# A change to a kernel

A Trainium2 kernel in raw Bass. Each change is traced through the code before it is run; then its result is given, and at the end why.

## The inputs

From the reference program:

~~~python
D_MODEL = 2048
BATCH = 1
SEQ = 256
DEPTH = 1
N_ATTN_HEADS = 8
HEAD_DIM = 128
ATTN_WIDTH = N_ATTN_HEADS * HEAD_DIM
POOL_WIDTH = D_MODEL - ATTN_WIDTH
POOL_WINDOWS = (2, 4, 8, 16)
N_POOL_GROUPS = len(POOL_WINDOWS)
POOL_GROUP_DIM = POOL_WIDTH // N_POOL_GROUPS
MIX_WIDTH = ATTN_WIDTH + POOL_WIDTH
IN_PROJ_WIDTH = 3 * ATTN_WIDTH + POOL_WIDTH
MOBA_BLOCK = 256
MOBA_TOPK = 3
Q_CHUNK = 32
ROT_DIM = HEAD_DIM // 4
ROPE_THETA = 500000.0
D_FF = 5632
EPS = 1e-6
NEG_INF = -1e30
MAX_POS_OFFSET = 1024
kernel_name = "hymba_moba_pool_macaron_layer"
_drawn_inputs = setup_inputs
def setup_inputs(seed: int = 0) -> dict:
    key = jax.random.key(seed)
    ks = jax.random.split(key, 20)
    f32 = jnp.float32
    def normal(k, shape, fan_in):
        return jax.random.normal(k, shape, f32) * (fan_in ** -0.5)
    def gain(k, shape):
        return 1.0 + 0.02 * jax.random.normal(k, shape, f32)
    x = jax.random.normal(ks[0], (BATCH, SEQ, D_MODEL), f32)
    offsets = jax.random.randint(ks[1], (BATCH, 1), 0, MAX_POS_OFFSET, dtype=jnp.int32)
    positions = (jnp.arange(SEQ, dtype=jnp.int32)[None, :] + offsets).astype(jnp.int32)
    return {
        "x": x,
        "positions": positions,
        "norm_ffn1": gain(ks[2], (DEPTH, D_MODEL)),
        "w1_gate": normal(ks[3], (DEPTH, D_MODEL, D_FF), D_MODEL),
        "w1_up": normal(ks[4], (DEPTH, D_MODEL, D_FF), D_MODEL),
        "w1_down": normal(ks[5], (DEPTH, D_FF, D_MODEL), D_FF),
        "norm_mix": gain(ks[6], (DEPTH, D_MODEL)),
        "w_in": normal(ks[7], (DEPTH, D_MODEL, IN_PROJ_WIDTH), D_MODEL),
        "pool_w": normal(ks[8], (DEPTH, N_POOL_GROUPS, POOL_GROUP_DIM, POOL_GROUP_DIM), POOL_GROUP_DIM),
        "pool_scale": 1.0 + 0.1 * jax.random.normal(ks[9], (DEPTH, POOL_WIDTH), f32),
        "w_out": normal(ks[10], (DEPTH, MIX_WIDTH, D_MODEL), MIX_WIDTH),
        "norm_ffn2": gain(ks[11], (DEPTH, D_MODEL)),
        "w2_gate": normal(ks[12], (DEPTH, D_MODEL, D_FF), D_MODEL),
        "w2_up": normal(ks[13], (DEPTH, D_MODEL, D_FF), D_MODEL),
        "w2_down": normal(ks[14], (DEPTH, D_FF, D_MODEL), D_FF),
        "norm_final": gain(ks[15], (D_MODEL,)),
    }
def setup_inputs(seed=0):
    import zlib
    import numpy as np
    out = dict(_drawn_inputs(seed))
    spreads = {}
    factors = {'norm_ffn1': 6.471, 'norm_mix': 5.027, 'norm_ffn2': 8.0, 'norm_final': 2.747}
    for name, (base, spread) in spreads.items():
        noise = np.random.default_rng([zlib.crc32(name.encode()), seed]).standard_normal(out[name].shape)
        drawn = base * np.exp(spread * noise) if base else spread * noise
        out[name] = __import__('jax').numpy.asarray(drawn.astype(out[name].dtype))
    for name, factor in factors.items():
        out[name] = (out[name] * factor).astype(out[name].dtype)
    return out
~~~

## The kernel

This version passes the check below. Parts that the changes do not touch are left out, as marked.

~~~python
from contextlib import ExitStack
import numpy as np
import concourse.bass as bass
from concourse import mybir
F32 = mybir.dt.float32
F32R = mybir.dt.float32r
I32 = mybir.dt.int32
ALU = mybir.AluOpType
ACT = mybir.ActivationFunctionType
AX_X = mybir.AxisListType.X
P = 128
D = 2048
S = 256
# ... lines 14 to 25 left out
FT = FF // P
SB = 4
QCOLS = SB * P
GATE_SBS = FF // QCOLS
# ... lines 30 to 56 left out
GATE_PIECES = (GATE_SBS - FAST_SBS) * 2 * SB_PIECES + FAST_SBS * FAST_PIECES
# ... lines 58 to 79 left out
DOWN_COUNT = tuple(len(pieces) for pieces in DOWN_PIECES)
# ... lines 81 to 147 left out
SQ = 32
# ... lines 149 to 162 left out
def layer_kernel(nc, x, positions, norm_ffn1, w1_gate, w1_up, w1_down, norm_mix, w_in, pool_w,
                 pool_scale, w_out, norm_ffn2, w2_gate, w2_up, w2_down, norm_final,
                 c_ident, c_mask, c_ratio, c_freq, out):
    with ExitStack() as ctx:
# ... lines 167 to 195 left out
        turned = at("turned", [P, 2 * SB, SB, SQ], F32, h_at + (FT - SB) * 2 * S * 4)
        squared = at("squared", [P, SB, 2 * SB, SQ], F32, h_at + (FT - 2) * 2 * S * 4)
        last_turned = at("last_turned", [P, 2 * SB, SB, SQ], F32, act_at)
# ... lines 199 to 204 left out
        last_block = at("last_block", [P, SB, S], F32, h_at + (FT - SB) * 2 * S * 4)
        x_block = at("x_block", [P, SB, S], F32, act_at + 12 * 2 * S * 4)
# ... lines 207 to 212 left out
        mix_lo = at("mix_lo", [P, GROUPS, 2, 2 * P], F32R, h_at + (KT + SB) * 2 * S * 4)
        pooled = at("pooled", [P, 2 * GROUPS, 2 * S], F32R, act_at + SB * 2 * S * 4)
# ... lines 215 to 218 left out
        rope_tmp = at("rope_tmp", [P, 2, SB, ROT], F32, pool_at)
# ... lines 220 to 287 left out
        h_turned = sem("h_turned")
        h_hi_ready = sem("h_hi_ready")
        h_ready = sem("h_ready")
# ... lines 291 to 343 left out
        ffns = [
            dict(gate=w1_gate, up=w1_up, down=w1_down, turn=0, first=0, sb=0, norm=0,
                 added=0, fast=0),
            dict(gate=w2_gate, up=w2_up, down=w2_down, turn=FFN_TURNS + MID_TURNS,
                 first=MID_FIRST + MID_PIECES, sb=GATE_SBS, norm=2, added=4 * ROW_BLOCKS,
# ... lines 349 to 353 left out
        def merges_of(f, i):
            return f["sb"] + i
# ... lines 356 to 370 left out
        def net(f):
            return f["sb"] // GATE_SBS
# ... lines 373 to 396 left out
        def _(sp):
# ... lines 398 to 458 left out
            def load_down(f):
                first = f["first"] + GATE_PIECES
                for c, (nb, kc) in enumerate(DOWN_CHUNKS[net(f)]):
                    if c == 1:
                        sp.wait_ge(lo_ready, first - 1)
                    if c in RESTORE_AT:
                        if c == RESTORE_AT[0]:
                            sp.wait_ge(product_ready, f["sb"] + GATE_SBS)
# ... lines 467 to 488 left out
            for f in ffns:
# ... lines 490 to 497 left out
                if f["turn"] == 0:
                    for c in range(4 * MID_TURNS):
                        sb, kc = c // 4, c % 4
# ... lines 501 to 505 left out
                        else:
                            load_wide(w_out, W0_ORDER[kc], (sb - 8) * QCOLS, MID_FIRST, c)
# ... lines 508 to 517 left out
        def _(pe):
# ... lines 519 to 661 left out
            def fast_gate_up(f, i, shift):
                first, fi = fast_first(f, i), f["sb"] + i
                pe.wait_ge(silu_ready, fi)
                for p, name in enumerate(ORDER):
# ... lines 666 to 668 left out
                    if name == "U6":
                        pe.wait_ge(product_ready, fi)
# ... lines 671 to 701 left out
            def down(f):
                first, sb, count = f["first"] + GATE_PIECES, f["sb"] + GATE_SBS, DOWN_COUNT[net(f)]
                chunks, pieces, begun = DOWN_CHUNKS[net(f)], DOWN_PIECES[net(f)], set()
                pe.wait_ge(silu_ready, sb)
                for p, (c, part) in enumerate(pieces):
                    nb, kc = chunks[c]
                    if nb == 0:
                        pe.wait_ge(h_ready, f["sb"] + kc + 1)
                    if nb == "unit" and kc == 0 and part == "F2":
                        pe.wait_ge(product_ready, sb)
# ... lines 712 to 858 left out
        def _(act_e):
# ... lines 860 to 917 left out
            def round_h(n, k, src):
                act_e.wait_ge(h_turned, EXCHANGED * (n + 1))
                act_e.activation(h[:, bass.ds(k, SB), 0:S].rearrange("p k (m j) -> p k m j", j=SQ),
                                 src[:, :, :, :].rearrange("p m k j -> p k m j"),
                                 ACT.Copy).then_inc(h_hi_ready, 1)
# ... lines 923 to 958 left out
                round_forms(f)
                silu(f["first"], f, True)
            def round_forms(f):
                act_e.wait_ge(raw_forms_ready, 2 * (f["fast"] // FAST_SBS + 1))
                act_e.activation(forms[:, 0, :, :, :], raw_forms[:, :, :, :],
                                 ACT.Copy).then_inc(forms_hi_ready, 1)
            def round_fast(turn, first, nth, p, shift):
                name = ORDER[p]
                act_e.wait_ge(piece_used, first + p - SPLIT_SLOTS + 1)
                if name in SUM_FOR:
                    act_e.wait_ge(summed, len(SUMS) * nth + SUMS.index(SUM_FOR[name]) + 1)
                elif name == "T3":
                    act_e.wait_ge(t3_landed, 16 * (nth + 1))
                else:
                    chunk = CHUNK_OF[name][0]
                    act_e.wait_ge(raw_landed[raw_slot(chunk, shift)],
                                  (turn + (2 if chunk in SECOND else 1)) * 16)
                act_e.activation(fast_split(w_hi, p, shift), fast_raw(name, shift),
                                 ACT.Copy).then_inc(hi_ready, 1)
            def copy_p1(first, fi):
                act_e.wait_ge(piece_used, first + ORDER.index("B1") + 1)
                act_e.wait_ge(product_ready, fi)
                act_e.activation(folds[:, 1, :], banks[:, P1_BANK, :],
                                 ACT.Copy).then_inc(p1_copied, 1)
            def silu_fast(merges):
                act_e.wait_ge(folded, merges + 1)
                for t in range(2):
                    ins = act_e.activation(gu[:, t, :], gu[:, t, :], ACT.Silu,
                                           scale=r_col[:, t:t + 1])
                ins.then_inc(silu_ready, 1)
            def fast_gate_up(f, i, shift):
                turn, first, fi = f["turn"] + 2 * i, fast_first(f, i), f["sb"] + i
                nth = f["fast"] + i - 1
                for p, name in enumerate(ORDER):
                    round_fast(turn, first, nth, p, shift)
                    if name == COPY_P1_AT:
                        copy_p1(first, fi)
                    if name == ROUND_FAST_AT:
                        round_h(fi - 1, SB * i - SB, turned)
                silu_fast(merges_of(f, i))
            def round_down(turn, f, first, p):
                c, part = DOWN_PIECES[net(f)][p]
                act_e.wait_ge(raw_landed[c % RAW_SLOTS], (turn + c // RAW_SLOTS + 1) * 16)
                act_e.wait_ge(piece_used, first + p - SPLIT_SLOTS + 1)
                if part in ("F1", "F3"):
                    act_e.wait_ge(row_summed, 4 * unit_count(f, *DOWN_CHUNKS[net(f)][c])
                                  + (2 if part == "F1" else 4))
                act_e.activation(down_split(w_hi, f, p), down_raw(f, p),
                                 ACT.Copy).then_inc(hi_ready, 1)
            def round_row_forms(f, n):
                act_e.wait_ge(raw_row_forms_ready, len(ROW_FORMS_AT) * net(f) + n + 1)
                act_e.activation(row_forms[:, 0, :, 2 * n:2 * n + 2, :], raw_row_forms[:, :, :, :],
                                 ACT.Copy).then_inc(row_forms_hi_ready, 1)
            def copy_row_p1(f, first, second):
                last = (1 + 3 * UNITS, 24 + 2 * UNITS)[second]
                act_e.wait_ge(piece_used, first + DOWN_PIECES[net(f)].index((last, "F0")) + 1)
                if second:
                    act_e.wait_ge(block_squared, 2 * ROW_BLOCKS * 3 + 4)
                else:
                    act_e.wait_ge(raw_row_forms_ready, len(ROW_FORMS_AT) * (net(f) + 1))
                act_e.activation(gu[:, 0, :], banks[:, P1_BANK, :],
                                 ACT.Copy).then_inc(row_p1_copied, 1)
            def down(f):
                turn, first = f["turn"] + GATE_TURNS, f["first"] + GATE_PIECES
                sb = f["sb"] + GATE_SBS
                for p in range(DOWN_COUNT[net(f)]):
                    round_down(turn, f, first, p)
                    if p - 2 in ROW_FORMS_AT:
                        round_row_forms(f, ROW_FORMS_AT.index(p - 2))
                    if p == ROW_LAST_H_AT:
                        round_h(sb - 1, FT - SB, last_turned)
                    if p == ROW_P1_AT[0]:
                        copy_row_p1(f, first, 0)
                    if f["turn"] and p == ROW_P1_AT[1]:
                        copy_row_p1(f, first, 1)
                    if f["turn"] and p == 19:
                        act_e.wait_ge(ones_ready, 1)
                        act_e.activation(col_tmp[:, 1, :], ones[:, 0:2],
                                         ACT.Sqrt).then_inc(sqrt_loaded, 1)
                    if f["turn"] == 0 and p in BLOCK_FEEDS:
                        act_e.wait_ge(gains_ready, 2)
                        feed_block(1, BLOCK_FEEDS.index(p))
                    if p in BLOCK_SQUARES[net(f)]:
                        nb = BLOCK_SQUARES[net(f)].index(p)
                        act_e.wait_ge(block_added, f["added"] + 2 * nb + 2)
                        act_e.wait_ge(row_folded, 8 * (folds_before(f, nb == 2 and net(f)) + 1))
                        square_block(f["norm"] + 1, nb)
            def last_rows(t):
                if t == 0:
                    act_e.wait_ge(block_squared, 2 * ROW_BLOCKS * 4 - 2)
                for n, cols in enumerate(LAST_HALVES):
                    act_e.wait_ge(last_added, 2 * t + n + 1)
                    act_e.activation(gu[:, t, n * S:(n + 1) * S], xr[:, t, cols], ACT.Square,
                                     accum_out=block_sums[:, t, ROW_BLOCKS - 1 + n:ROW_BLOCKS + n])\
                         .then_inc(last_squared, 1)
                act_e.wait_ge(sqrt_loaded, 1)
                act_e.wait_ge(last_squared, 2 * t + 2)
                act_e.wait_ge(sum_begun, 2 + t)
                act_e.activation(col_tmp[:, 0, t:t + 1], block_sums[:, t, ROW_BLOCKS:], ACT.Sqrt,
                                 bias=early_sum[:, t:t + 1]).then_inc(roots_ready, 1)
                act_e.wait_ge(r_ready, 4 + t)
                act_e.wait_ge(block_gained, 2 * ROW_BLOCKS - 2)
                for cols in SCALED_BY_ACT:
                    act_e.activation(out_rows[:, t, cols], out_rows[:, t, cols], ACT.Copy,
                                     scale=r_col[:, t:t + 1]).then_inc(row_scaled_act, 1)
            def middle():
                for p in range(MID_PIECES):
                    round_piece(MID_TURN, MID_FIRST, p)
                    if p == 4:
                        for dst, src in (
                            (pool_w_sb[:, :, :, :], pool_w.rearrange("g (c p) d -> p g c d", p=P)),
                            (mask[:, 0:P], c_mask[:, 0:P]),
                            (mask[:, P:3 * P], c_mask[:, S:2 * S]),
                            (ratio[:, :, :], c_ratio.rearrange("p (g t) -> p g t", g=GROUPS)),
                            (freq[:, :, :], c_freq.rearrange("(o a) r -> o a r", o=1)
                             .broadcast_to((P, 2, ROT))),
                            (pos[:, 0:1], positions[:, 0:P].rearrange("o (p a) -> (o p) a", a=1)),
                            (pos[:, 1:2], positions[:, P:S].rearrange("o (p a) -> (o p) a", a=1)),
                        ):
                            act_e.dma_start(dst, src).then_inc(mixconst_landed, 16)
                    if p == LAST_FEED_AT:
                        feed_block(1, 3, last_block)
                    if p == SQUARE_AT:
                        act_e.wait_ge(block_added, 2 * ROW_BLOCKS)
                        square_block(1, 3)
                    if p == 10:
                        square_roots(1)
                        act_e.wait_ge(trig_step, TRIG_STEPS)
                        act_e.activation(sin[:, :, :], trig[:, 1, :, :], ACT.Sin).then_inc(sines_ready, 1)
                        act_e.activation(cos[:, :, :], trig[:, 2, :, :], ACT.Sin).then_inc(sines_ready, 1)
                    for s in range(4):
                        if p == ROW_ENDS[QK_BLOCKS[s]] + 3:
                            scale_rows(s)
                    if p in (ROW_ENDS[V0] + 3, ROW_ENDS[V1] + 3):
                        vb = 0 if p == ROW_ENDS[V0] + 3 else 1
                        act_e.wait_ge(piece_used, MID_FIRST + ROW_ENDS[V_BLOCKS[vb]])
                        act_e.wait_ge(r_ready, 2)
                        for t in range(2):
                            act_e.activation(v[:, t, vb * QCOLS:(vb + 1) * QCOLS],
                                             banks[:, ROW_BANKS[V_BLOCKS[vb]] + t, :], ACT.Copy,
# ... lines 1099 to 1171 left out
        def _(dve):
            def split_piece(first, p):
# ... lines 1174 to 1176 left out
                dve.tensor_tensor(w_lo[:, s, :], raw[:, (p // 2) % RAW_SLOTS, off:off + PIECE],
                                  w_hi[:, s, :].bitcast(F32), ALU.subtract).then_inc(lo_ready, 1)
            def split_tile(p, k):
                dve.wait_ge((tile_hi_ready, hi_ready)[k], p + 1)
                w, off = slice(k * QCOLS, (k + 1) * QCOLS), p * PIECE + k * QCOLS
                dve.tensor_tensor(w_lo[:, p, w], raw[:, 0, off:off + QCOLS],
                                  w_hi[:, p, w].bitcast(F32),
                                  ALU.subtract).then_inc((tile_lo_ready, lo_ready)[k], 1)
            def feed_pair(norm, k, srcs):
                dve.wait_ge(act_hi_ready, norm * KT + k + 2)
                for j, src in enumerate(srcs):
                    dve.scalar_tensor_tensor(
                        act[:, k + j, S:2 * S], src, gains[:, norm * KT + k + j:norm * KT + k + j + 1],
                        act[:, k + j, 0:S].bitcast(F32), ALU.mult, ALU.subtract).then_inc(act_ready, 1)
# ... lines 1191 to 1193 left out
            def turn_squares(dst, src, first, count):
                for m in range(first, first + count):
                    i, j = m // SB, m % SB
                    rows, cols = slice(j * SQ, (j + 1) * SQ), slice(i * SQ, (i + 1) * SQ)
                    ins = dve.transpose(
                        dst[cols, :, :].rearrange("p k (t q) -> p k t q", t=2)[:, :, :, rows],
                        src[rows, :, :].rearrange("p t (k q) -> p k t q", k=SB)[:, :, :, cols])
# ... lines 1201 to 1229 left out
            def square_h(n):
                dve.wait_ge(product_ready, n + 1)
                dve.transpose(squared[:, :, :, :].rearrange("p c m j -> p m c j"),
                              gu[:, :, :].rearrange("p t (k c i) -> p (t k) c i", c=SB, i=SQ))\
                   .then_inc(h_squared, 1)
            def split_h(n, k, src):
                dve.wait_ge(h_hi_ready, n + 1)
                by_square = "p k (m j) -> p k m j"
                dve.tensor_tensor(h[:, bass.ds(k, SB), S:2 * S].rearrange(by_square, j=SQ),
                                  src[:, :, :, :].rearrange("p m k j -> p k m j"),
                                  h[:, bass.ds(k, SB), 0:S].rearrange(by_square, j=SQ).bitcast(F32),
                                  ALU.subtract).then_inc(h_ready, 1)
# ... lines 1242 to 1295 left out
            def make_forms(f):
# ... lines 1297 to 1312 left out
                for near, far, pairs in ((slice(0, 2), slice(2, 4), slice(0, 2)),
# ... lines 1314 to 1317 left out
                    form_stepped(dve.tensor_tensor(s5, a21, a22, ALU.subtract))
                    form_stepped(dve.tensor_tensor(s2, a11, s5, ALU.subtract))
                    dve.tensor_tensor(s7, a21, a11, ALU.subtract)
                    dve.tensor_tensor(s12, a12, s2, ALU.subtract).then_inc(raw_forms_ready, 1)
            def split_forms(f):
# ... lines 1323 to 1325 left out
                dve.tensor_tensor(forms[:, 1, :, :, :], raw_forms[:, :, :, :],
                                  forms[:, 0, :, :, :].bitcast(F32),
                                  ALU.subtract).then_inc(forms_ready, 1)
# ... lines 1329 to 1361 left out
            def split_fast(first, p, shift):
                dve.wait_ge(hi_ready, first + p + 1)
                dve.tensor_tensor(fast_split(w_lo, p, shift), fast_raw(ORDER[p], shift),
                                  fast_split(w_hi, p, shift).bitcast(F32),
                                  ALU.subtract).then_inc(lo_ready, 1)
            def merge(first, merges):
                dve.wait_ge(piece_used, first)
                dve.wait_ge(folded, merges)
                dve.tensor_tensor(folds[:, :, :], banks[:, UP_BANK:UP_BANK + 2, :], folds[:, :, :],
                                  ALU.add).then_inc(merged, 1)
            def merged_product(n, merges):
                dve.wait_ge(merged, merges)
                dve.wait_ge(silu_ready, n + 1)
                for t in range(2):
                    ins = dve.scalar_tensor_tensor(gu[:, t, :], folds[:, t, :], r_col[:, t:t + 1],
                                                   gu[:, t, :], ALU.mult, ALU.mult)
                ins.then_inc(product_ready, 1)
            def fold_c11(first, nth):
                dve.wait_ge(piece_used, first + ORDER.index("B21") + 1)
                dve.wait_ge(p1_copied, nth + 1)
                dve.tensor_tensor(gu[:, 0, :], banks[:, GATE_BANK, :], folds[:, 1, :],
                                  ALU.add).then_inc(fold_step, 1)
            def fold_v(first, nth):
                dve.wait_ge(piece_used, first + ORDER.index("T2") + 1)
                dve.tensor_tensor(gu[:, 1, :], banks[:, R6_BANK, :], folds[:, 1, :],
                                  ALU.subtract).then_inc(fold_step, 1)
            def fold_v_n5(nth):
                dve.wait_ge(fold_step, 4 * nth + 2)
                dve.tensor_tensor(folds[:, 0, :], banks[:, N5_BANK, :], gu[:, 1, :],
                                  ALU.add).then_inc(fold_step, 1)
            def fold_v_n7(first, nth):
                dve.wait_ge(piece_used, first + ORDER.index("T3") + 1)
                dve.wait_ge(fold_step, 4 * nth + 3)
                dve.tensor_tensor(gu[:, 1, :], banks[:, N7_BANK, :], gu[:, 1, :],
                                  ALU.add).then_inc(fold_step, 1)
            def fold_c21(nth):
                dve.wait_ge(fold_step, 4 * nth + 4)
                dve.tensor_tensor(gu[:, 1, :], banks[:, GATE_BANK + 1, :], gu[:, 1, :], ALU.subtract)
            def fold_v_n5_n7():
                dve.tensor_tensor(folds[:, 1, :], banks[:, N7_BANK, :], folds[:, 0, :],
                                  ALU.add).then_inc(folded, 1)
            def fast_gate_up(f, i, shift):
                turn, first, fi = f["turn"] + 2 * i, fast_first(f, i), f["sb"] + i
                nth = f["fast"] + i - 1
                for p, name in enumerate(ORDER):
                    split_fast(first, p, shift)
                    if name == "G10":
                        merge(first, merges_of(f, i))
                        add_sum("t1_far", first, nth, turn, shift)
                        add_sum("t3_far", first, nth, turn, shift)
                    elif name == "G14":
                        merged_product(fi - 1, merges_of(f, i))
                        square_h(fi - 1)
                    elif name == "F1":
                        add_sum("t2_far", first, nth, turn, shift)
                    elif name == "B0":
                        add_sum("t4_far", first, nth, turn, shift)
                    elif name == "B1":
                        add_sum("t1", first, nth, turn, shift)
                    elif name == "B21":
                        add_sum("t2", first, nth, turn, shift)
                    elif name == "F2":
                        add_sum("t4", first, nth, turn, shift)
                    elif name == "U8":
                        fold_c11(first, nth)
                        fold_v(first, nth)
                    elif name == "T3":
                        fold_v_n5(nth)
                    elif name == "U12":
                        fold_v_n7(first, nth)
                    elif name == "B22":
# ... lines 1433 to 1439 stand in the diff
                                  down_split(w_hi, f, p).bitcast(F32),
                                  ALU.subtract).then_inc(lo_ready, 1)
            row_form_steps = [0]
            def make_row_forms(f, n):
                def stepped(ins):
                    row_form_steps[0] += 1
                    ins.then_inc(row_form_step, 1)
                    dve.wait_ge(row_form_step, row_form_steps[0])
                done = len(ROW_FORMS_AT) * net(f) + n
                tiles = slice(4 * n, 4 * n + 4)
                dve.wait_ge(h_ready, f["sb"] + n + 1)
                dve.wait_ge(row_forms_ready, done)
                if n == 0:
                    dve.wait_ge(h_squared, f["sb"] + GATE_SBS)
                    dve.wait_ge(piece_used, f["first"] + GATE_PIECES)
                whole = gu[:, :, :].rearrange("p a (b n) -> p (a b) n", n=S)
                dve.tensor_tensor(whole, h[:, tiles, 0:S].bitcast(F32),
                                  h[:, tiles, S:2 * S].bitcast(F32),
                                  ALU.add).then_inc(row_whole_ready, 1)
                dve.wait_ge(row_whole_ready, done + 1)
                pairs = gu[:, :, :].rearrange("p i (k t n) -> p i k t n", k=2, t=2)
                a11, a21 = (pairs[:, :, 0, t, :] for t in range(2))
                a12, a22 = (pairs[:, :, 1, t, :] for t in range(2))
                s5, s7, s2, s12 = (raw_row_forms[:, m, :, :] for m in range(4))
                stepped(dve.tensor_tensor(s5, a21, a22, ALU.subtract))
                stepped(dve.tensor_tensor(s2, a11, s5, ALU.subtract))
                stepped(dve.tensor_tensor(s7, a21, a11, ALU.subtract))
                dve.tensor_tensor(s12, a12, s2, ALU.subtract).then_inc(raw_row_forms_ready, 1)
            def split_row_forms(f, n):
                done = len(ROW_FORMS_AT) * net(f) + n
                dve.wait_ge(row_forms_hi_ready, done + 1)
                dve.wait_ge(raw_row_forms_ready, done + 1)
                dve.tensor_tensor(row_forms[:, 1, :, 2 * n:2 * n + 2, :], raw_row_forms[:, :, :, :],
                                  row_forms[:, 0, :, 2 * n:2 * n + 2, :].bitcast(F32),
                                  ALU.subtract).then_inc(row_forms_ready, 1)
            def add_row_sums(f, first, p):
                c, part = DOWN_PIECES[net(f)][p]
                done = 4 * unit_count(f, *DOWN_CHUNKS[net(f)][c])
                w11, w12, w21, w22 = (raw[:, c % RAW_SLOTS, n * QCOLS:(n + 1) * QCOLS]
                                      for n in range(4))
                dve.wait_ge(lo_ready, first + p + 1)
                if part == "F0":
                    dve.tensor_tensor(w11, w11, w12, ALU.add).then_inc(row_summed, 1)
                    dve.wait_ge(row_summed, done + 1)
                    dve.tensor_tensor(w12, w12, w22, ALU.add).then_inc(row_summed, 1)
                else:
                    dve.wait_ge(row_summed, done + 2)
                    dve.tensor_tensor(w11, w11, w22, ALU.add).then_inc(row_summed, 1)
                    dve.wait_ge(row_summed, done + 3)
                    dve.tensor_tensor(w21, w21, w11, ALU.add).then_inc(row_summed, 1)
            def fold_rows(f, n, second):
                done = 8 * folds_before(f, second) + 2 * n
                rows = [[xr[:, t, nb * QCOLS:(nb + 1) * QCOLS]
                         for nb in (2 * second, 2 * second + 1)] for t in range(2)]
                low, high = gu[:, 0, :], gu[:, 1, :]
                def add_half(row, part, weight):
                    return dve.scalar_tensor_tensor(row, part, weight, row, ALU.mult, ALU.add)
                dve.wait_ge(block_added, f["added"] + 4 + 2 * second)
                dve.wait_ge(row_folded, done)
                if n == 0:
                    dve.wait_ge(row_p1_copied, folds_before(f, second) + 1)
                    add_half(rows[0][0], low, 0.5).then_inc(row_folded, 1)
                    dve.wait_ge(row_folded, done + 1)
                    dve.tensor_tensor(low, banks[:, R6_BANK, :], low,
                                      ALU.subtract).then_inc(row_folded, 1)
                elif n == 1:
                    dve.tensor_tensor(high, banks[:, N5_BANK, :], low,
                                      ALU.add).then_inc(row_folded, 1)
                    dve.wait_ge(row_folded, done + 1)
                    dve.tensor_tensor(low, banks[:, N7_BANK, :], low,
                                      ALU.add).then_inc(row_folded, 1)
                elif n == 2:
                    add_half(rows[0][1], high, 0.5).then_inc(row_folded, 1)
                    add_half(rows[1][0], low, -0.5).then_inc(row_folded, 1)
                else:
                    dve.tensor_tensor(high, banks[:, N7_BANK, :], high,
                                      ALU.add).then_inc(row_folded, 1)
                    dve.wait_ge(row_folded, done + 1)
                    add_half(rows[1][1], high, 0.5).then_inc(row_folded, 1)
            def down(f):
                first, sb = f["first"] + GATE_PIECES, f["sb"] + GATE_SBS
                for p, (c, part) in enumerate(DOWN_PIECES[net(f)]):
                    split_down(f, first, p)
                    if p == ADD_AT:
                        merge(first, merges_of(f, GATE_SBS))
                        merged_product(sb - 1, merges_of(f, GATE_SBS))
                    if p == TURN_H_AT:
                        square_h(sb - 1)
                    if part in ("F0", "F1"):
                        add_row_sums(f, first, p)
                    if p in ROW_FORMS_AT:
                        make_row_forms(f, ROW_FORMS_AT.index(p))
# ... lines 1532 to 1537 stand in the diff
                            dve.wait_ge(x_restored, (net(f) + 1) * 16 * len(RESTORE_AT))
                            add_block(nb, DOWN_BANKS[nb], 0.5, first + BLOCK_ENDS[net(f)][nb])
                    for second in range(1 + net(f)):
                        if 0 <= p - FOLD_AT[second] < 4:
                            fold_rows(f, p - FOLD_AT[second], second)
                    if f["turn"] == 0:
                        for b, begin in enumerate(BLOCK_TURNS_AT):
                            if 0 <= p - begin < TURN_STEPS:
                                dve.wait_ge(row_folded, 8)
                                if b:
                                    dve.wait_ge(act_ready, KT + 4 * b)
                                turn_block(b, 2 * b + 2, p - begin, TURN_STEPS)
                        if p in BLOCK_FEEDS:
                            feed_block(1, BLOCK_FEEDS.index(p))
                    else:
                        if p in BLOCK_GAINS:
                            dve.wait_ge(row_folded, 8 * 3)
                            dve.wait_ge(piece_used, first + SECOND_LAST)
                            gain_block(BLOCK_GAINS.index(p))
                        if p == EARLY_MEAN_AT:
                            begin_sum()
            def begin_sum():
                dve.wait_ge(block_squared, 2 * ROW_BLOCKS * 3 + 2 * ROW_BLOCKS - 2)
                dve.tensor_reduce(col_tmp[:, 1, :], block_sums[:, :, 0:ROW_BLOCKS - 1], AX_X,
                                  ALU.add).then_inc(sums_added, 1)
                dve.wait_ge(sums_added, 4)
                dve.tensor_scalar(early_sum[:, :], col_tmp[:, 1, :], D * EPS, None,
                                  ALU.add).then_inc(sum_begun, 1)
            def gain_block(nb):
                dve.wait_ge(out_gain_landed, 16)
                dve.wait_ge(block_added, ffns[1]["added"] + 2 * nb + 2)
                cols = slice(nb * QCOLS, (nb + 1) * QCOLS)
                for t in range(2):
                    dve.scalar_tensor_tensor(out_rows[:, t, cols], xr[:, t, cols], 2 * ROOT_D,
                                             out_gain[:, cols], ALU.mult,
                                             ALU.mult).then_inc(block_gained, 1)
                if nb == 0:
                    last = out_gain[:, SCALED_BY_DVE[2]]
                    dve.tensor_scalar(last, last, 2 * ROOT_D, None,
                                      ALU.mult).then_inc(last_gain_scaled, 1)
            def last_rows(t):
                nb = ROW_BLOCKS - 1
                dve.wait_ge(tail_half, t + 1)
                for n, cols in enumerate(LAST_HALVES):
                    dve.scalar_tensor_tensor(
                        xr[:, t, cols], banks[:, DOWN_BANKS[nb] + t, n * S:(n + 1) * S], 0.5,
                        xr[:, t, cols], ALU.mult, ALU.add).then_inc(last_added, 1)
                early, whole = early_sum[:, t:t + 1], whole_sum[:, t:t + 1]
                y, tmp, r = col_tmp[:, 0, t:t + 1], col_tmp[:, 1, t:t + 1], r_col[:, t:t + 1]
                dve.wait_ge(last_squared, 2 * t + 1)
                dve.wait_ge(sum_begun, 1 + t)
                dve.tensor_tensor(early, early, block_sums[:, t, nb:nb + 1],
                                  ALU.add).then_inc(sum_begun, 1)
                dve.wait_ge(last_squared, 2 * t + 2)
                dve.wait_ge(sum_begun, 2 + t)
                dve.tensor_tensor(whole, block_sums[:, t, nb + 1:nb + 2], early,
                                  ALU.add).then_inc(whole_ready, 1)
                dve.wait_ge(whole_ready, 1 + t)
                dve.wait_ge(roots_ready, 4 + t)
                step(dve.reciprocal(tmp, y))
                step(dve.scalar_tensor_tensor(tmp, whole, tmp, y, ALU.mult, ALU.add))
                dve.reciprocal(r, tmp).then_inc(r_ready, 1)
                dve.wait_ge(r_ready, 4 + t)
                dve.wait_ge(last_added, 2 * t + 2)
                dve.wait_ge(block_gained, 2 * ROW_BLOCKS - 2)
                dve.wait_ge(last_gain_scaled, 1)
                early_cols, next_cols, last = SCALED_BY_DVE
# ... lines 1605 to 1609 left out
            def angles():
# ... lines 1611 to 1622 left out
                step(dve.tensor_scalar(turns, turns, ROUND_MAGIC, None, ALU.subtract))
# ... lines 1624 to 1630 left out
            def rotate(s):
# ... lines 1632 to 1634 left out
                rot = gu[:, :, :].rearrange("p t (k q) -> p t k q", k=SB)[:, :, :, 0:ROT]
                half = ROT // 2
                by_head = lambda table, a, b: table[:, :, a:b].unsqueeze(2).to_broadcast(
                    [P, 2, SB, b - a])
# ... lines 1639 to 1646 left out
            def turn_qk(s, step):
# ... lines 1648 to 1650 left out
                ins = turn_squares(qk[:, k:k + SB, :], gu, first, min(3, 16 - first))
# ... lines 1652 to 1654 left out
            def near_window(g):
# ... lines 1656 to 1673 left out
                dve.scalar_tensor_tensor(own, cur, 1.0 / WINDOWS[g], own, ALU.mult,
                                         ALU.subtract).then_inc(pooled_lo_groups, 1)
            def middle():
                for p in range(MID_PIECES):
# ... lines 1678 to 1744 left out
                    if (p - VALUES_AT - 5) % HEAD_STEP == 0 and 0 <= hd < HEADS:
                        dve.wait_ge(attn_hi_ready, hd + 1)
                        dve.tensor_tensor(h[:, hd, S:2 * S], banks[:, 3, 0:S],
                                          h[:, hd, 0:S].bitcast(F32),
                                          ALU.subtract).then_inc(attn_ready, 1)
                    if p in MIX_WEIGHTS_AT:
# ... lines 1751 to 1753 left out
                        dve.tensor_tensor(mix_lo[:, gs, :, :], pool_w_sb[:, gs, :, :],
                                          mix_hi[:, gs, :, :].bitcast(F32),
                                          ALU.subtract).then_inc(mix_lo_ready, 1)
                    if p in POOLED_AT:
                        for j, g in enumerate(POOLED_AT[p]):
                            dve.wait_ge(pooled_hi_ready, (1 if g >= 2 else 3) + j)
                            dve.tensor_tensor(pooled[:, 2 * g:2 * g + 2, S:2 * S],
                                              u[:, 2 * g:2 * g + 2, :],
                                              pooled[:, 2 * g:2 * g + 2, 0:S].bitcast(F32),
                                              ALU.subtract).then_inc(pooled_lo_ready, 1)
                    if p == MIXED_AT:
                        for j, g in enumerate(MIX_GROUPS):
                            for db in range(2):
                                k = 2 * g + db
                                dve.wait_ge(pool_mix_hi, 2 * j + db + 1)
                                dve.scalar_tensor_tensor(
                                    h[:, HEADS + k, S:2 * S], mixed_sums(g, db),
                                    gains[:, 3 * KT + k:3 * KT + k + 1],
                                    h[:, HEADS + k, 0:S].bitcast(F32), ALU.mult,
                                    ALU.subtract).then_inc(pool_mix_ready, 1)
                    if p >= W0 + 8:
                        nb = (p - W0) // 8
                        if p % 8 == ADD_AT:
                            add_block(nb - 1, W_BANKS[nb - 1], 1.0, MID_FIRST + W0 + 8 * nb)
                        if 0 <= p % 8 - ADD_AT < 4:
                            turn_block(nb - 1, W_ADDED + 2 * nb, p % 8 - ADD_AT, 4)
                        if p % 8 == SQUARE_AT:
                            feed_block(2, nb - 1)
            dve.memset(ones[:, :], 1.0).then_inc(ones_ready, 1)
            dve.wait_ge(gains_turned, 1)
            dve.tensor_copy(gains[:, 0:KT], banks[:, 7, 0:KT]).then_inc(gains_ready, 1)
            for f in ffns:
                if f["turn"] == 0:
                    first_gate_up()
                else:
                    gate_up_by_block(f)
                with dve.Fori(0, FAST_SBS // 2) as m:
                    fast_gate_up(f, 2 * m + 1, 0)
                    fast_gate_up(f, 2 * m + 2, 2)
                down(f)
                if f["turn"] == 0:
                    middle()
            for t in range(2):
                last_rows(t)
        @block.gpsimd
        def _(pool):
            def far_windows():
                n = [0]
                def step(ins):
                    n[0] += 1
                    ins.then_inc(pool_step, 1)
                    pool.wait_ge(pool_step, n[0])
                for g in (3, 2):
                    pool.wait_ge(u_ready, U_GROUPS.index(g) + 1)
                    own = u[:, 2 * g:2 * g + 2, :]
                    cur = own
                    for j in range(g + 1):
                        d = 2 ** j
                        nxt = window[:, j % 2, :, :]
                        pool.tensor_copy(nxt[:, :, 0:d], cur[:, :, 0:d])
                        step(pool.tensor_tensor(nxt[:, :, d:S], cur[:, :, d:S], cur[:, :, 0:S - d],
                                                ALU.add))
                        cur = nxt
                    step(pool.tensor_tensor(cur[:, :, 0:16], cur[:, :, 0:16],
                                            ratio[:, g, :].unsqueeze(1).to_broadcast([P, 2, 16]),
                                            ALU.mult))
                    step(pool.tensor_scalar(cur, cur, 1.0 / WINDOWS[g], None, ALU.mult))
                    pool.tensor_tensor(own, cur, own, ALU.subtract).then_inc(pooled_hi_groups, 1)
            def exchange(n, dst):
                pool.wait_ge(h_squared, n + 1)
                for q in range(SB):
                    for c in range(SB):
                        for_half = dst[c * SQ:(c + 1) * SQ, :, :, :].rearrange(
# ... lines 1827 to 1838 stand in the diff
                    pool.dma_start(raw[:, slot, 0:PIECE].rearrange("p (t n) -> p t n", n=QCOLS),
# ... lines 1840 to 1845 stand in the diff
                    far_windows()
TRIG_STEPS = 11
QK_TILES = (0, HEADS, SB, HEADS + SB)
_INS = ["x", "positions", "norm_ffn1", "w1_gate", "w1_up", "w1_down", "norm_mix", "w_in", "pool_w",
        "pool_scale", "w_out", "norm_ffn2", "w2_gate", "w2_up", "w2_down", "norm_final"]
_DROP_LEAD = {"x", "w1_gate", "w1_up", "w1_down", "w_in", "pool_w", "w_out", "w2_gate", "w2_up",
              "w2_down"}
def shape_constants():
    q = np.arange(P)[:, None]
    k = np.arange(S)[None, :]
    mask = np.concatenate([np.where(k <= q + t * P, 0.0, MASKED) for t in range(2)], axis=1)
    t = np.arange(16)
    ratio = np.concatenate([w / np.minimum(t + 1, w) for w in WINDOWS])
    freq = THETA ** (-np.arange(0, ROT, 2, dtype=np.float64) / ROT)
    sign = np.where(np.arange(ROT) < ROT // 2, -1.0, 1.0)
    f = np.float32
    return {
        "c_ident": np.eye(P, dtype=f),
        "c_mask": mask.astype(f),
        "c_ratio": np.broadcast_to(ratio.astype(f), (P, 16 * GROUPS)).copy(),
        "c_freq": np.stack([np.concatenate([freq, freq]), sign]).astype(f),
    }
def build(nc, args):
    layer_kernel(nc, **args)
def kernel(**inputs):
    import concourse.bacc as _bacc
    from concourse import mybir as _mybir
    from concourse.bass_utils import run_bass_kernel_spmd as _run
    nc = _bacc.Bacc("TRN2", target_bir_lowering=False, num_devices=1)
    arrays, args = {}, {}
    named = {n: np.ascontiguousarray(inputs[n]) for n in _INS}
    named.update(shape_constants())
    for name, a in named.items():
        arrays[f"in_{name}"] = a
        ap = nc.dram_tensor(f"in_{name}", a.shape, _mybir.dt.from_np(a.dtype),
                            kind="ExternalInput").ap()
        args[name] = ap[0] if name in _DROP_LEAD else ap
    o = nc.dram_tensor("out_0", (1, S, D), _mybir.dt.float32, kind="ExternalOutput").ap()
    args["out"] = o[0]
    build(nc, args)
    r = _run(nc, [arrays], core_ids=[0])
    return r.results[0]["out_0"]
~~~

## The check

Each version is built for the chip and then run in the instruction-level simulator with its race detector on. The run must end, and the outputs must be finite and agree with the reference within bounds. A version can fail by a data race, a semaphore race, a deadlock, NaN or inf, wrong values, a read of memory that it has not written, or a refusal by the build. The simulator fills memory that was never written with NaN and refuses most reads of bytes that still belong to an earlier tile.

## Change 1, to the kernel above

~~~diff
--- before.py
+++ after.py
@@ -1433,7 +1433,6 @@
                         fold_c21(nth)
                     elif name == "U14":
                         fold_v_n5_n7()
-                        split_h(fi - 1, SB * i - SB, turned)
             def split_down(f, first, p):
                 dve.wait_ge(hi_ready, first + p + 1)
                 dve.tensor_tensor(down_split(w_lo, f, p), down_raw(f, p),
@@ -1532,6 +1531,7 @@
                     if p - 3 in ROW_FORMS_AT:
                         split_row_forms(f, ROW_FORMS_AT.index(p - 3))
                     if p == ROW_LAST_H_AT + 1:
+                        dve.wait_ge(h_ready, sb - 1)
                         split_h(sb - 1, FT - SB, last_turned)
                     for nb, at_piece in BLOCK_ADDS[net(f)].items():
                         if p == at_piece:
@@ -1827,12 +1827,21 @@
                             "p (t q) k j -> p t q (k j)", q=SB)[:, :, q, :]
                         pool.dma_start(for_half, squared[q * SQ:(q + 1) * SQ, c, :, :]
                                      .rearrange("p (t k) j -> p t (k j)", k=SB)).then_inc(h_turned, 16)
+            def split_h(n, k):
+                pool.wait_ge(h_hi_ready, n + 1)
+                pool.wait_ge(h_ready, n)
+                by_square = "p k (m j) -> p k m j"
+                pool.tensor_tensor(h[:, k:k + SB, S:2 * S].rearrange(by_square, j=SQ),
+                                   turned[:, :, :, :].rearrange("p m k j -> p k m j"),
+                                   h[:, k:k + SB, 0:S].rearrange(by_square, j=SQ).bitcast(F32),
+                                   ALU.subtract).then_inc(h_ready, 1)
             for f in ffns:
                 if f["turn"]:
                     pool.wait_ge(block_added, f["added"])
                     pool.dma_start(x_saved.rearrange("(t p) n -> p t n", p=P),
                                    xr[:, :, :]).then_inc(x_stored, 16)
                 for i in range(1, GATE_SBS):
+                    pool.wait_ge(h_ready, f["sb"] + i - 1)
                     exchange(f["sb"] + i - 1, turned)
                     slot = raw_slot("u0", 0 if i % 2 else 2)
                     pool.wait_ge(summed, len(SUMS) * (f["fast"] + i - 1) + SUMS.index("t1") + 1)
@@ -1840,6 +1849,7 @@
                                    f["up"][2 * P:4 * P, i * QCOLS:(i + 1) * QCOLS]
                                    .rearrange("(t p) n -> p t n", p=P),
                                    accum_op=ALU.add).then_inc(t3_landed, 16)
+                    split_h(f["sb"] + i - 1, SB * (i - 1))
                 exchange(f["sb"] + GATE_SBS - 1, last_turned)
                 if f["turn"] == 0:
                     pool.wait_ge(qk_ready, 4)
~~~

### Trace

1. Hunks in order.
 - DVE `fast_gate_up` loses `split_h(fi - 1, SB * i - SB, turned)` at "U14".
 - DVE `down` gains `dve.wait_ge(h_ready, sb - 1)` before its remaining `split_h`.
 - Pool gains a `split_h`: it waits on `h_hi_ready` and `h_ready`, reads `turned` and `h[..., 0:S]`, writes `h[..., S:2*S]`, and increments `h_ready`.
 - The Pool loop gains `pool.wait_ge(h_ready, f["sb"] + i - 1)` before `exchange`.
 - The loop also calls `split_h` after the t3 accumulate DMA.

2. Counts. QCOLS is 512 and D_FF is 5632, so GATE_SBS is 11 and i runs 1 to 10.
 - FFN 1: Pool splits n = 0..9 and `h_ready` goes 1..10. DVE waits for sb - 1 = 10 and makes it 11.
 - FFN 2: the first Pool wait is `h_ready` >= 11. n = 11..20 raise it to 21; DVE waits for 21 and makes it 22.

3. Can two increments of `h_ready` from different engines meet one wait in either order? Pool's n = 9 precedes DVE's increment by the new DVE wait. DVE's 11th precedes Pool's n = 11 by `pool.wait_ge(h_ready, n)`. The sequence is total.

4. Reuse of `turned`. `exchange(1)` in trip i=2 waits `h_ready` >= 1, so split 0 has finished reading. That split waited `h_hi_ready` >= 1, so ACT's `round_h(0)` has read `turned` too. For i=6 the value is 5, for i=10 it is 9. The removed DVE order, split then `square_h` then `h_squared`, is replaced by this wait. The Trainium skill warns that consecutive Pool instructions are not a barrier between Q7 cores; here a semaphore wait stands between them.

5. Data for the Pool split. ACT's `round_h` waits `h_turned` for all of exchange n and then increments `h_hi_ready`; Pool waits n + 1. Both inputs are complete. The tiles are `SB * (i - 1)`: 0..3, then 20..23 at i=6, then 36..39 at i=10, matching ACT's `SB * i - SB`.

6. Operands. The output viewed as p k m j is [128, 4, 8, 32], and `turned` [128, 8, 4, 32] rearranges to the same shape. All operands are SBUF, so the GpSimd ban on PSUM is not touched. The engine, dtype and subtraction mirror the DVE form, and `i` is a Python integer here.

7. Deadlock? In trip i Pool issues the exchange and t3 before blocking on `h_hi_ready`. Of Pool's work, ACT's `round_h` waits only for that exchange, and ACT's "T3" waits only for that t3 DMA. The `h_ready` waiters shown are the Pool loop, DVE and PE in `down`. No printed waiter holds back ACT's `round_h` of the same trip.

8. Consumers in `down`. `make_row_forms` waits `h_ready` at `f["sb"] + n + 1`; PE waits `f["sb"] + kc + 1` when nb == 0. These now order Pool's writes instead of DVE's. The chunk order is left out, so whether another nb reads an h tile first is not visible.

9. Last block. `turned` starts at tile FT - SB = 40 and takes 4096 bytes, tiles 40 and 41. ACT's `round_h(sb - 1, FT - SB, last_turned)` writes the first half of tiles 40..43. Is Pool's read of `turned` in split n = 9 over by then? ACT waits `h_turned`, raised by `exchange(10, last_turned)`, which Pool issues after that split in program order. No `h_ready` wait precedes this exchange. DVE's new wait guards only its own write and comes at ROW_LAST_H_AT + 1. A completion order from Pool compute to a later Pool DMA is not something the Trainium skill grants. Other chains exist: PE's nb == 0 waits reach ACT through `piece_used`, and `raw_row_forms_ready` through `make_row_forms`. Their positions are left out. Between the two accesses stand the last merge, product, transpose and sixteen DMAs, so the distance is long in time. This stays open.

10. Old contents in FFN 2. Pool writes tile 0 after ACT's `round_h` wrote the same tile's first half, so ACT's ordering after PE's mixing reads carries over through `h_hi_ready`; `h_squared` carries DVE's order.

11. Weighing. Counters, shapes and reuse inside the loop close. The riskiest access is Pool's last read of `turned` against ACT's write of tiles 40 and 41, ordered by Pool's issue of the last exchange and `act_e.wait_ge(h_turned, EXCHANGED * (n + 1))`, possibly also by unseen PE waits. No printed line makes a failure certain; a pass is the likelier forecast, with a data race as the main alternative.

Verdict before the run: it passes the check (chance of passing: 62 in 100).

### Result

The version failed with a data race.

~~~text
RaceCondition: Single-core race (core 0)
WRITE(h_51) without proper synchronization with prior op READ(turned_65) which is Pool instruction #185, but this WRITE is only synchronized with Pool instructions through #167.
Prior Instruction I-10901 :  PL TensorTensor wait:S[h_ready]>=9 out=[dt.float32r@h_51_set+18688:[[22528, 128], [512, 4], [1, 256]]] in=[dt.float32@turned_65_set:[[1024, 128], [32, 4], [128, 8], [1, 32]], dt.float32@h_51_set+18432:[[22528, 128], [512, 4], [1, 256]]] op=AluOpType.subtract  update:S[h_ready]++1
Current Instruction I-6610 : ACT Activation wait:S[h_turned]>=2816 out=[dt.float32r@h_51_set+20480:[[22528, 128], [512, 4], [1, 256]]] in=[dt.float32@last_turned_67_set:[[1024, 128], [32, 4], [128, 8], [1, 32]], 0, 1, 0] func=ActivationFunctionType.Copy  update:S[h_hi_ready]++1
~~~

## Trying a fix

Step 9 found it: Pool #185, waiting `h_ready` >= 9, is split n = 9 reading `turned`; ACT I-6610, waiting `h_turned` >= 2816, is `round_h(10, 40, last_turned)`. A Pool wait for ten splits before the last exchange supplies the missing completion order, as inside the loop.

~~~diff
--- before.py
+++ after.py
@@ -1851,4 +1851,5 @@
                                    accum_op=ALU.add).then_inc(t3_landed, 16)
                     split_h(f["sb"] + i - 1, SB * (i - 1))
+                pool.wait_ge(h_ready, f["sb"] + GATE_SBS - 1)
                 exchange(f["sb"] + GATE_SBS - 1, last_turned)
                 if f["turn"] == 0:
~~~

The wait asks for 10 in FFN 1 and 21 in FFN 2, exactly the counts that Pool's tenth split leaves, so it cannot deadlock. DVE's next increment follows the exchange through `h_turned` and `h_hi_ready`, so the wait has no semaphore race. ACT then inherits the split's completion from the exchange. The remaining risk is a second race in left-out lines, such as FFN 2's reuse of `h`; a pass is likelier. Chance of passing: 85 in 100.

The patched version passed the check.

The run confirms that the wait before the last exchange closes the reported race and brings no other; it was not on a chip. The patch cures the fault and keeps the move to Pool. It gives up issuing the last exchange while that FFN's tenth split still runs. ACT could instead wait on `h_ready` before its last `round_h`, which would leave the exchange free.

## Why change 1 failed

To the race detector, a Pool DMA issued after a Pool compute does not show that the compute has finished, as the message's text on synchronization shows. In the passing kernel DVE did this split before `square_h(sb - 1)`, and `h_squared` carried that order to the exchange.

The Trainium skill says consecutive Pool instructions do not hold the Q7 cores together. Whether the write would ever overtake the read on a chip is unclear.

The trace in hindsight. Step 9 reached the exact pair, correctly found tiles 40 and 41, noted "No `h_ready` wait precedes this exchange", and said that order from Pool compute to a later Pool DMA is not granted. It then set "the distance is long in time" against this, though elapsed time orders nothing for a race detector. The merge, product and transpose that it counted in between have no printed wait on `h_ready`, so they need not come after the split. Nor do the "Other chains" of step 9 cover the pair: the message says that ACT's write is synchronized with Pool only through #167, and the split is #185.

Step 11 went wrong by calling the access "ordered by Pool's issue of the last exchange", which step 9 had just denied.

Step 4 said the removed DVE order "is replaced by this wait". That holds for the ten exchanges inside the loop only; in the failing version `exchange(f["sb"] + GATE_SBS - 1, last_turned)` stands after the loop with no wait but the one on `h_squared`. The patched version gives it the wait that the others have.

The added `dve.wait_ge(h_ready, sb - 1)` protects DVE's `split_h` alone, and ACT's write comes before that split. The other counts, 10, 11, 21 and 22, hold. Step 6 wrote that the engine mirrors the DVE form; the engine is what the change moved, while the dtype and the subtraction do stay the same.

To carry over. When a reader of a buffer moves from DVE to Pool, check every later writer of the aliased bytes, the one after the loop included, for a wait or an explicit drain that covers the reader's completion, made by the writer or by something it waits for; a Pool DMA merely issued after a Pool compute does not supply it.
